# A change to a kernel

A Trainium2 kernel in raw Bass. Each change is traced through the code before it is run; then its result is given, and at the end why.

## The inputs

From the reference program:

~~~python
D_MODEL = 1024
BATCH = 1
SEQ = 256
DEPTH = 1
HEAD_DIM = 64
Q_BLOCK = 128
RMS_EPS = 1e-6
NEG_INF = -1e30
FORCE_SCORE = 1e9
N_BUCKETS = 32
BUCKET_EXACT = 16
BUCKET_MAX_DIST = 2048
A_HEADS = 4
A_CMP_LEN = 32
A_CMP_STRIDE = 16
A_PHI_HIDDEN = 128
A_SEL_BLOCK = 64
A_SEL_TOPK = 16
A_WINDOW = 512
B_GROUPS = ((128, 1), (512, 4), (2048, 16))
B_HEADS_PER_GROUP = 2
B_HEADS = B_HEADS_PER_GROUP * len(B_GROUPS)
C_HEADS = 4
D_HEADS = 4
D_Q_LORA = 256
D_KV_LORA = 128
D_NOPE = 64
D_ROPE = 32
D_VDIM = 64
ROPE_THETA = 10000.0
D_FF = 2816
FFN_CONV_WIDTH = 3
N_BRANCHES = 4
IN_SPLITS = (
    A_HEADS * HEAD_DIM,
    6 * HEAD_DIM,
    3 * A_HEADS,
    3 * B_HEADS * HEAD_DIM,
    3 * C_HEADS * HEAD_DIM,
    C_HEADS,
    D_Q_LORA,
    D_KV_LORA,
    D_ROPE,
)
D_IN = sum(IN_SPLITS)
A_OUT = A_HEADS * HEAD_DIM
B_OUT = B_HEADS_PER_GROUP * HEAD_DIM
C_OUT = C_HEADS * HEAD_DIM
D_OUT = D_HEADS * D_VDIM
DEPTH_2 = 2
CHUNK = 64
N_MEM = 256
EPS = 1e-6
IDX_HEADS = 8
def setup_inputs(seed=0):
    out = dict(first_inputs(seed))
    for name, value in second_inputs(seed + 1).items():
        if name != "x":
            out[name + "_2"] = value
    return out
def setup_inputs(seed=0):
    import zlib
    import numpy as np
    out = dict(_drawn_inputs(seed))
    spreads = {}
    factors = {'mla_q_norm': 3.219,
     'l0_ffn1_norm_2': 7.658,
     'l0_mix_norm_2': 3.895,
     'l0_a_q_norm_2': 8.0,
     'l0_a_k_norm_2': 8.0,
     'l0_idx_k_norm_2': 6.261,
     'l0_b_q_norm_2': 8.0,
     'l0_b_k_norm_2': 8.0,
     'l0_b_lq1_2': 8.0,
     'l0_b_lk1_2': 8.0,
     'l0_b_lq2_2': 21.416,
     'l0_b_subln_2': 8.0,
     'l0_mem_norm_2': 8.0,
     'l0_mem_src_norm_2': 8.0,
     'l0_mem_q_norm_2': 8.0,
     'l0_mem_k_norm_2': 8.0,
     'l0_ffn2_norm_2': 8.0,
     'l1_ffn1_norm_2': 8.0,
     'l1_mix_norm_2': 8.0,
     'l1_c_q_norm_2': 8.0,
     'l1_c_k_norm_2': 8.0,
     'l1_c_rel_bias_2': 4.272,
     'l1_mem_norm_2': 8.0,
     'l1_mem_src_norm_2': 8.0,
     'l1_mem_q_norm_2': 8.0,
     'l1_mem_k_norm_2': 8.0,
     'l1_ffn2_norm_2': 32.293,
     'l0_b_lk2_2': 8.0}
    for name, (base, spread) in spreads.items():
        noise = np.random.default_rng([zlib.crc32(name.encode()), seed]).standard_normal(out[name].shape)
        drawn = base * np.exp(spread * noise) if base else spread * noise
        out[name] = jnp.asarray(drawn.astype(out[name].dtype))
    for name, factor in factors.items():
        out[name] = (out[name] * factor).astype(out[name].dtype)
    return out
~~~

## The kernel

This version passes the check below. Parts that the changes do not touch are left out, as marked.

~~~python
import math
import numpy as np
import concourse.bass as bass
from concourse import mybir
F32 = mybir.dt.float32
F32R = mybir.dt.float32r
ACT = mybir.ActivationFunctionType
ALU = mybir.AluOpType
AX = mybir.AxisListType
P = 128
S = 256
NB = S // P
D = 1024
KT = D // P
DH = 64
FF = 2816
FT = FF // P
# ... lines 18 to 20 left out
HALF = 512
SLOT = 2048
RING = 4
# ... lines 24 to 46 left out
CONST = Columns(ident=P, upto=P, ones=P, causal=S, cmp_mask=30, cmp_valid=2, cos=2 * 16, sin=2 * 16)
TABLE = Columns(hot_rel=TOE, hot_t5=TOE, rel_mask=TOE)
PARAM = Columns(mla_q=2, mla_kv=1, a_q=1, a_k=1, idx_k=1, b_q=1, b_k=1, subln=1, c_q=1, c_k=1,
# ... lines 50 to 53 left out
def constants():
    c = np.zeros((P, CONST.n), np.float32)
    p = np.arange(P)
    CONST(c, "ident")[:] = np.eye(P)
# ... lines 58 to 84 left out
class Matrix:
    def __init__(self, first, count, width):
        self.first, self.count, self.width = first, count, width
        self.per = SLOT // width
        self.slots = -(-count // self.per)
    def slot(self, i):
        return self.first + i // self.per
    def offset(self, i):
        return i % self.per * self.width
# ... lines 94 to 102 left out
def first_in_columns():
# ... lines 104 to 115 left out
    rows = (h64(kv, 3) + h64(kv, 5) + list(range(640, 652)) + list(range(b + 768, b + 1152))
            + list(range(c + 512, c + 768)) + list(range(2572, 2576)) + list(range(2576, 2992)))
    return tiles, rows
# ... lines 119 to 122 left out
def stream_plan():
    plan = [("in_t", 15 * KT, P), ("in_n", 3 * KT, HALF), ("mla", 3, HALF), ("phi", 32, P)]
    for i in range(4):
        plan += [(f"branch{i}", 2 if i == 1 else 4, HALF), (f"gate{i}", 2 * KT, HALF)]
    plan += [("w_o", 2 * KT, HALF), ("up", FT * 2 * KT, P), ("down", 2 * FT, HALF)]
    for layer in range(2):
        plan += [(f"up1_{layer}", FT * 2 * KT, P), (f"down1_{layer}", 2 * FT, HALF)]
        if layer == 0:
            plan += [("even", 7 * KT, HALF), ("even_tail", KT, S), ("even_out", 2 * KT, HALF)]
        else:
            plan += [("odd", 6 * KT, HALF), ("odd_out", 2 * KT, HALF)]
        plan += [(f"wkv{layer}", 2 * KT, HALF), (f"wq{layer}", KT, HALF), (f"wo{layer}", 8, HALF)]
        plan += [(f"up2_{layer}", FT * 2 * KT, P), (f"down2_{layer}", 2 * FT, HALF)]
    out, first = {}, 0
    for name, count, width in plan:
        out[name] = Matrix(first, count, width)
        first += out[name].slots
    return out, first
def pack_stream(x):
    plan, slots = stream_plan()
    out = np.zeros((slots, P, SLOT), np.float32)
    def pairs(g, u):
        g, u = by_chunk(g, P), by_chunk(u, P)
        return [piece for f in range(FT) for piece in g[f * KT:(f + 1) * KT] + u[f * KT:(f + 1) * KT]]
    w_in = x["w_in"][0]
    tiles, rows = first_in_columns()
    pieces = {"in_t": by_chunk(w_in[:, tiles], P), "in_n": by_chunk(w_in[:, rows], HALF)}
    w1 = [x[n][0].reshape(32, DH, P) for n in ("nsa_phi_k_w1", "nsa_phi_v_w1")]
    pieces["phi"] = [np.concatenate([w[i] for w in w1], 0) for i in range(32)]
    pieces["mla"] = by_chunk(x["mla_w_uq"][0], HALF) + by_chunk(x["mla_w_ukv"][0], HALF)
    for i, n in enumerate("abcd"):
# ... lines 154 to 175 left out
    for name, m in plan.items():
        assert len(pieces[name]) == m.count, name
        for i, piece in enumerate(pieces[name]):
            at = m.offset(i)
            out[m.slot(i), :, at:at + piece.shape[1]] = piece
# ... lines 181 to 205 left out
def pack_rows(x):
    first = [x[n][0] for n in ("norm_attn_pre", "norm_ffn_pre", "norm_attn_post", "norm_ffn_post")]
    rest = [x[f"l{layer}_{n}_2"] for layer in range(2)
            for n in ("ffn1_norm", "mix_norm", "mem_src_norm", "mem_norm", "ffn2_norm")]
    return np.stack(first + rest)
# ... lines 211 to 213 left out
NAMES = ["squares_ready", "sums_ready", "means_ready", "roots_ready", "rows_scaled", "tiles_turned",
         "turned_by_act", "turned_by_dve", "highs_ready", "banks_filled", "drained_by_act", "drained_by_dve",
         "gates_ready", "hidden_ready", "convolved", "scores_ready", "logits_ready", "probs_ready",
         "probs_turned", "probs_copied", "out_ready", "out_taken", "inputs_ready", "partial_ready",
# ... lines 218 to 220 left out
        self.engine, self.sem, self.n = engine, sem, 0
    def __call__(self, instruction):
        self.n += 1
        instruction.then_inc(self.sem, 1)
        self.engine.wait_ge(self.sem, self.n)
class Core:
    def __init__(self, nc, stream):
        self.nc = nc
        self.plan, self.slots = stream_plan()
        self.stream = stream
        self.top = -(-nc.sbuf_base // 64) * 64
        self.limit = nc.sbuf_usable_end
        t = self.tile
        raw_at = self.top
        self.raw = t("raw", [P, RING, SLOT])
        self.low = self.over("low", [P, RING, SLOT], F32R, raw_at)
        self.high = t("high", [P, RING, SLOT], F32R)
        self.h = t("h", [P, NB, D])
        self.xh = t("xh", [P, KT, S], F32R)
        self.xl = t("xl", [P, KT, S], F32R)
# ... lines 241 to 248 left out
        self.t = t("t", [P, 24, S])
        self.oh = self.over("oh", [P, KT, S], F32R, turned)
        self.ol = self.over("ol", [P, KT, S], F32R, turned + KT * S * 4)
        xn = self.xn_at = self.top
        self.xn = t("xn", [P, NB, D])
        self.latent_h = self.over("latent_h", [P, 3, S], F32R, xn)
        self.latent_l = self.over("latent_l", [P, 3, S], F32R, xn + 3 * S * 4)
        self.forget = self.over("forget", [P, NB, 4, S], F32, xn)
        self.taken = self.over("taken", [P, NB, S], F32, xn)
        work = self.top
        self.logit = t("logit", [P, 2, 2, S])
        self.prob = t("prob", [P, 2, 2, S])
        self.prob_t = t("prob_t", [P, 2, 4, P])
        self.square = self.over("square", [P, 3, D], F32, work)
        self.bias = t("bias", [P, 16, S])
        self.gain = t("gain", [P, D])
        self.gain2 = t("gain2", [P, D])
        self.const = t("const", [P, CONST.n])
        self.param = t("param", [P, PARAM.n])
        self.stat = t("stat", [P, 80])
        self.nmax = t("nmax", [P, 64])
        self.den = t("den", [P, 64])
        self.rden = t("rden", [P, 64])
        self.small = t("small", [P, 192])
        self.ident = CONST(self.const, "ident")
        self.products = self.u[:, 1, 2600:3368].rearrange("p (b g h d) -> p b g h d", b=NB, g=3, h=2)
        self.bank = [nc.alloc_psum_tensor(f"bank{i}", [P, HALF], F32) for i in range(8)]
        sem = nc.alloc_semaphore
        self.slot_loaded = [sem(f"slot_loaded{i}") for i in range(RING)]
        self.high_split, self.low_split, self.slot_used = sem("high_split"), sem("low_split"), sem("slot_used")
# ... lines 279 to 281 left out
        self.act_next = self.dve_next = 0
        self.loads = 0
    def tile(self, name, shape, dtype=F32):
        size = int(np.prod(shape[1:])) * 4
        out = self.nc.alloc_sbuf_tensor_at(name, shape, dtype, offset=self.top)
        self.top += -(-size // 64) * 64
        assert self.top <= self.limit, (name, self.top, self.limit)
        return out
    def over(self, name, shape, dtype, at):
        return self.nc.alloc_sbuf_tensor_at(name, shape, dtype, offset=at)
    def split_high(self, act, last):
        for n in range(self.act_next, min(last + LEAD, self.slots - 1) + 1):
            act.wait_ge(self.slot_loaded[n % RING], 16 * (n // RING + 1))
            act.activation(self.high[:, n % RING, :], self.raw[:, n % RING, :], ACT.Copy).then_inc(self.high_split, 1)
            self.act_next = n + 1
    def split_low(self, dve, last):
        for n in range(self.dve_next, min(last + LEAD, self.slots - 1) + 1):
            dve.wait_ge(self.high_split, n + 1)
            dve.tensor_tensor(self.low[:, n % RING, :], self.raw[:, n % RING, :],
                              self.high[:, n % RING, :].bitcast(F32), ALU.subtract).then_inc(self.low_split, 1)
            self.dve_next = n + 1
    def piece(self, pe, m, i, width=None):
        if i % m.per == 0:
            pe.wait_ge(self.low_split, m.slot(i) + 1)
        at, r = m.offset(i), m.slot(i) % RING
        cut = slice(at, at + (width or m.width))
        return self.high[:, r, cut], self.low[:, r, cut]
    def release(self, instruction, m, i):
        if m.ends_slot(i):
# ... lines 311 to 313 left out
    def wait_output(self, engine, m, i, s, others):
        if m.ends_slot(i):
            engine.wait_ge(self.slot_used, m.slot(i) + 1)
        else:
            engine.wait_ge(s["banks_filled"], others)
def mm3(pe, out, left, right, start, stop):
    (lh, ll), (rh, rl) = left, right
    pe.matmul(out, lh, rh, start=start, stop=False)
    pe.matmul(out, lh, rl, start=False, stop=False)
    return pe.matmul(out, ll, rh, start=False, stop=stop)
def mm(pe, out, left, right, start, stop):
    return pe.matmul(out, left, right, start=start, stop=stop)
class Stage:
    def __init__(self, core):
        self.core = core
# ... lines 329 to 336 left out
class Setup(Stage):
# ... lines 338 to 341 left out
    def gpsimd(self, pool, s):
# ... lines 343 to 347 left out
        pool.dma_start(c.gain[:, :], self.dram["rows"][0:1, :].to_broadcast([P, D])).then_inc(c.loaded, 16)
# ... lines 349 to 354 left out
    def tensor(self, pe, s):
        c = self.core
        pe.wait_ge(c.loaded, 80)
        mm(pe, c.bank[0][0:10, 0:TOE], PARAM(c.param, "rel")[0:32], TABLE(self.table, "hot_rel")[0:32],
           True, True).then_inc(s["out_ready"], 1)
        mm(pe, c.bank[1][0:12, 0:TOE], PARAM(c.param, "t5")[0:32], TABLE(self.table, "hot_t5")[0:32],
# ... lines 361 to 373 left out
class Loads:
    def __init__(self, *pairs):
        self.pairs = pairs
    def start(self, core, pool):
        for dst, src in self.pairs:
            pool.dma_start(dst, src).then_inc(core.loaded, 16)
            core.loads += 1
    def finish(self, core, pool):
        pool.wait_ge(core.loaded, 16 * core.loads)
def spread(rows, wide):
    heads = rows.shape[0]
    return wide[0:heads], bass.AP(tensor=rows.tensor, offset=rows.offset, ap=[[TOE, heads], [0, P], [1, TOE]])
def toeplitz(wide, heads):
    return bass.AP(tensor=wide.tensor, offset=wide.offset + P - 1, ap=[[TOE - 1, P], [P * TOE, heads], [1, S]])
class Turn(Stage):
    def __init__(self, core, segments, groups, loads=None):
# ... lines 390 to 392 left out
        for src, *_ in segments:
            self.at.append(cols)
            cols += src.shape[1]
        self.cols = cols
        assert cols <= 80
        self.by = [("act", "dve") if g[3] == "pair" else (("act",) if i % 2 == 0 else ("dve",))
                   for i, g in enumerate(groups)]
    def drained(self, engine, g):
        return sum(engine in b for b in self.by[:g + 1])
    def gpsimd(self, pool, s):
        if self.loads:
            self.loads.start(self.core, pool)
            self.loads.finish(self.core, pool)
    def tensor(self, pe, s):
        c = self.core
        for g, (need, sources, width, kind, dst, gain) in enumerate(self.groups):
# ... lines 409 to 415 left out
            for j, src in enumerate(sources):
                last = pe.transpose(c.bank[g % 4][0:width, j * P:(j + 1) * P], src, self.core.ident)
            last.then_inc(s["tiles_turned"], 1)
    def scalar(self, act, s):
        c = self.core
        for i, (src, dst, gain, factor) in enumerate(self.segments):
            if i >= 3:
                act.wait_ge(s["sums_ready"], i - 2)
            h, w = src.shape[1], src.shape[2]
            sq = c.square[:, i % 3, 0:h * w].rearrange("p (h w) -> p h w", w=w)
            act.activation(sq, src, ACT.Square).then_inc(s["squares_ready"], 1)
# ... lines 427 to 429 left out
        for g, (need, sources, width, kind, dst, gain) in enumerate(self.groups):
            if "act" not in self.by[g]:
                continue
# ... lines 433 to 435 left out
            if gain is None:
                i = act.activation(out, ps, ACT.Copy)
            else:
                i = act.activation(out, ps, ACT.Copy, scale=gain)
            i.then_inc(s["turned_by_act"], 1)
    def vector(self, dve, s):
        c = self.core
        step = Steps(dve, s["dve_step"])
        for i, (src, dst, gain, factor) in enumerate(self.segments):
            h, w = src.shape[1], src.shape[2]
# ... lines 446 to 450 left out
        for i, (src, dst, gain, factor) in enumerate(self.segments):
            h, w = src.shape[1], src.shape[2]
# ... lines 453 to 460 left out
        for i, (src, dst, gain, factor) in enumerate(self.segments):
            h, w = src.shape[1], src.shape[2]
            dst = src if dst is None else dst
            r = c.stat[:, self.at[i]:self.at[i] + h]
            if gain is not None:
                m = dve.scalar_tensor_tensor(dst[:, 0, :], src[:, 0, :], r, gain, ALU.mult, ALU.mult)
            elif h == 1:
                m = dve.tensor_scalar(dst[:, 0, :], src[:, 0, :], r, None, ALU.mult)
            else:
                m = dve.tensor_tensor(dst, src, r.unsqueeze(2).to_broadcast([P, h, w]), ALU.mult)
            m.then_inc(s["rows_scaled"], 1)
        for g, (need, sources, width, kind, dst, gain) in enumerate(self.groups):
            if "dve" not in self.by[g]:
                continue
            ps = c.bank[g % 4][0:width, 0:len(sources) * P].rearrange("p (n q) -> p n q", q=P)
            dve.wait_ge(s["tiles_turned"], g + 1)
            if kind == "pair":
                dve.wait_ge(s["turned_by_act"], self.drained("act", g))
                hi = dst[0].bitcast(F32)
                if gain is None:
# ... lines 481 to 483 left out
            elif gain is None:
# ... lines 485 to 488 left out
def norm_turn(core, src, gain, dst_h, dst_l, loads=None, norm=True):
    segments, groups = [], []
    for b in range(NB):
        rows = src[:, b:b + 1, :]
        if norm:
            segments.append((rows, core.xn[:, b:b + 1, :], gain, 1.0))
        rows = core.xn[:, b, :] if norm else src[:, b, :]
# ... lines 496 to 501 left out
    def __init__(self, core, name, tiles, loads=None):
        super().__init__(core)
        self.m, self.tiles, self.loads = core.plan[name], tiles, loads
        self.last = [(t + 1) * KT - 1 for t in range(tiles)]
# ... lines 506 to 534 left out
class Project(Stage):
    def __init__(self, core, x, jobs, loads=None):
# ... lines 537 to 544 left out
    def tensor(self, pe, s):
        c = self.core
        xh, xl = self.x
        for n, (m, i0, kts, width, dst) in enumerate(self.jobs):
# ... lines 549 to 563 left out
        for n, (m, i0, kts, width, dst) in enumerate(self.jobs):
# ... lines 565 to 569 left out
        for n, (m, i0, kts, width, dst) in enumerate(self.jobs):
# ... lines 571 to 573 left out
class Residual(Stage):
    def __init__(self, core, name, x, kts, factor=1.0, gain=None, loads=None):
# ... lines 576 to 581 left out
    def tensor(self, pe, s):
        c, m = self.core, self.m
        xh, xl = self.x
        for k in range(self.kts):
            self.input_wait(pe, s, k)
            for half in range(2):
                i = 2 * k + half
                w = c.piece(pe, m, i)
                for b in range(NB):
                    cut = slice(b * P, (b + 1) * P)
                    last = mm3(pe, c.bank[4 + 2 * b + half][:, :], (xh[:, k, cut], xl[:, k, cut]), w,
# ... lines 593 to 596 left out
    def scalar(self, act, s):
        c = self.core
        c.split_high(act, self.m.slot(self.m.count - 1))
        if self.gain is None:
            return
        act.wait_ge(c.slot_used, self.m.slot(self.m.count - 1) + 1)
# ... lines 603 to 608 left out
    def vector(self, dve, s):
        c = self.core
        c.split_low(dve, self.m.slot(self.m.count - 1))
        step = Steps(dve, s["dve_step"])
        dve.wait_ge(c.slot_used, self.m.slot(self.m.count - 1) + 1)
        if self.gain is not None:
# ... lines 615 to 621 left out
        for b in range(NB):
            for half in range(2):
                ps = c.bank[4 + 2 * b + half][:, :]
                cut = slice(half * HALF, (half + 1) * HALF)
                if self.gain is None:
# ... lines 627 to 631 left out
class Ffn(Residual):
    def __init__(self, core, up, down, factor=1.0, gain=None, conv=False, loads=None):
        super().__init__(core, down, (core.hh, core.hl), FT, factor, gain, loads)
        self.up, self.conv = core.plan[up], conv
    def tensor(self, pe, s):
        c = self.core
        for f in range(FT):
            if f >= 4:
                pe.wait_ge(s["hidden_ready"], f - 3)
            for part in range(2):
                for k in range(KT):
                    i = (2 * f + part) * KT + k
                    last = mm3(pe, c.bank[f % 4][:, part * S:(part + 1) * S], c.piece(pe, self.up, i),
                               (c.xh[:, k, :], c.xl[:, k, :]), k == 0, k == KT - 1)
# ... lines 646 to 649 left out
    def buffers(self, f):
        c = self.core
        gate, value = c.square[:, 0, (f % 2) * HALF:(f % 2) * HALF + S], c.square[:, 0, (f % 2) * HALF + S:(f % 2 + 1) * HALF]
        return gate, value, c.square[:, 1, (f % 2) * S:(f % 2 + 1) * S], c.square[:, 2, (f % 2) * S:(f % 2 + 1) * S]
    def scalar(self, act, s):
        c = self.core
        w = PARAM(c.param, "conv_w").rearrange("p (j f) -> p j f", j=3)
        bias = PARAM(c.param, "conv_b")
        for f in range(FT):
            c.split_high(act, self.up.first + f)
            ps = c.bank[f % 4]
            gate, value, silu, product = self.buffers(f)
            act.wait_ge(c.slot_used, self.up.first + f + 1)
            if f >= 2:
                act.wait_ge(s["gates_ready"], f - 1)
            if self.conv:
                act.activation(gate, ps[:, 0:S], ACT.Identity, bias=bias[:, f:f + 1], scale=w[:, 2, f:f + 1])
                act.activation(value, ps[:, S:HALF], ACT.Identity, bias=bias[:, FT + f:FT + f + 1],
                               scale=w[:, 2, FT + f:FT + f + 1]).then_inc(s["partial_ready"], 1)
# ... lines 669 to 675 left out
    def vector(self, dve, s):
# ... lines 677 to 679 left out
        for f in range(FT):
            c.split_low(dve, self.up.first + f)
            ps = c.bank[f % 4]
            gate, value, silu, product = self.buffers(f)
            if self.conv:
                dve.wait_ge(s["partial_ready"], f + 1)
                for j in (1, 0):
                    back = 2 - j
                    for part, buf, col in ((0, gate, f), (1, value, FT + f)):
                        i = dve.scalar_tensor_tensor(buf[:, back:S], ps[:, part * S:(part + 1) * S - back],
                                                     w[:, j, col:col + 1], buf[:, back:S], ALU.mult, ALU.add)
                        if j == 1 or part == 0:
# ... lines 692 to 698 left out
            dve.tensor_tensor(product, silu, value if self.conv else ps[:, S:HALF], ALU.mult)\
# ... lines 700 to 704 left out
class Merge(Stage):
    TILES = ((0, 1), (2,), (3, 4), (5, 6))
    def tensor(self, pe, s):
        c = self.core
        for n in range(4):
            branch, gate = c.plan[f"branch{n}"], c.plan[f"gate{n}"]
# ... lines 711 to 713 left out
            for half in range(2):
                for j, k in enumerate(kts):
                    i = half * len(kts) + j
                    w = c.piece(pe, branch, i)
                    for b in range(NB):
                        cut = slice(b * P, (b + 1) * P)
                        last = mm3(pe, c.bank[4 + 2 * half + b][:, :], (c.oh[:, k, cut], c.ol[:, k, cut]), w,
                                   j == 0, j == len(kts) - 1)
                    c.release(last, branch, i)
            for half in range(2):
                for k in range(KT):
                    i = half * KT + k
                    w = c.piece(pe, gate, i)
                    for b in range(NB):
                        cut = slice(b * P, (b + 1) * P)
                        last = mm3(pe, c.bank[2 * half + b][:, :], (c.xh[:, k, cut], c.xl[:, k, cut]), w,
                                   k == 0, k == KT - 1)
                    c.release(last, gate, i)
    def scalar(self, act, s):
        c = self.core
        for n in range(4):
            gate = c.plan[f"gate{n}"]
            for half in range(2):
                c.split_high(act, gate.first + 2 * half + 1)
                act.wait_ge(c.slot_used, gate.first + 2 * half + 2)
# ... lines 739 to 744 left out
    def vector(self, dve, s):
        c = self.core
        step = Steps(dve, s["dve_step"])
        for n in range(4):
            gate = c.plan[f"gate{n}"]
            for half in range(2):
                c.split_low(dve, gate.first + 2 * half + 1)
# ... lines 752 to 762 left out
class Unit:
    def __init__(self, q, k, v, parts, scale, dv, finish, cols, bias=None, minus=False, extra=None):
        self.q, self.k, self.v, self.parts, self.scale, self.dv = q, k, v, parts, scale, dv
        self.finish, self.cols, self.bias, self.minus, self.extra = finish, cols, bias, minus, extra
        self.n, self.nk = len(q), sum(parts)
class Attention(Stage):
    def __init__(self, core, units, before=None, loads=None):
        super().__init__(core)
        self.units, self.before, self.loads = units, before, loads
    def gpsimd(self, pool, s):
        if self.loads:
            self.loads.start(self.core, pool)
            self.loads.finish(self.core, pool)
    def scores(self, i):
        u = self.units[i]
        return self.core.bank[i % 2][:, :].rearrange("p (n k) -> p n k", n=2)[:, 0:u.n, 0:u.nk]
    def tensor(self, pe, s):
        c, units = self.core, self.units
        def score(i):
            u = units[i]
            if i >= 2:
                pe.wait_ge(s["logits_ready" if units[i - 2].bias is not None else "probs_ready"], i - 1)
            ps = self.scores(i)
            for j in range(u.n):
                last = mm(pe, ps[:, j, :], u.q[j], u.k[j], True, True)
            last.then_inc(s["scores_ready"], 1)
        score(0)
        score(1)
        for i, u in enumerate(units):
            pe.wait_ge(s["probs_ready"], i + 1)
            if i >= 2:
                pe.wait_ge(s["probs_copied"], i - 1)
            for j in range(u.n):
                for t, size in enumerate(u.parts):
                    at = (j * len(u.parts) + t) * P
                    last = pe.transpose(c.bank[2 + i % 2][0:size, at:at + P],
                                        c.prob[:, i % 2, j, t * P:t * P + size], c.ident)
            last.then_inc(s["probs_turned"], 1)
            if i + 2 < len(units):
                score(i + 2)
            pe.wait_ge(s["probs_copied"], i + 1)
            if i >= 2:
                pe.wait_ge(s["out_taken"], i - 1)
            for j in range(u.n):
                for t, size in enumerate(u.parts):
                    last = mm(pe, c.bank[4 + i % 2][:, j * u.dv:(j + 1) * u.dv],
                              c.prob_t[0:size, i % 2, j * len(u.parts) + t, :], u.v[j][t],
                              t == 0, t == len(u.parts) - 1)
            last.then_inc(s["out_ready"], 1)
    def scalar(self, act, s):
        c, units = self.core, self.units
        c.split_high(act, -LEAD)
        def exp(i):
            u = units[i]
            act.wait_ge(s["logits_ready"], i + 1)
            if i >= 2:
                act.wait_ge(s["probs_turned"], i - 1)
            for j in range(u.n):
                src, scale = (c.logit[:, i % 2, j, 0:u.nk], 1.0) if u.bias is not None else (self.scores(i)[:, j, :], u.scale)
                col = u.cols.start + j * (u.cols.step or 1)
                last = act.activation(c.prob[:, i % 2, j, 0:u.nk], src, ACT.Exp, bias=c.nmax[:, col:col + 1],
                                      scale=scale, accum_out=c.den[:, col:col + 1])
            last.then_inc(s["probs_ready"], 1)
        exp(0)
        for i, u in enumerate(units):
            if i + 1 < len(units):
                exp(i + 1)
            act.wait_ge(s["probs_turned"], i + 1)
            if i >= 2:
                act.wait_ge(s["out_ready"], i - 1)
            size, tiles = u.parts[0], u.n * len(u.parts)
            act.activation(c.prob_t[0:size, i % 2, 0:tiles, :],
                           c.bank[2 + i % 2][0:size, 0:tiles * P].rearrange("p (n q) -> p n q", q=P),
                           ACT.Copy).then_inc(s["probs_copied"], 1)
    def vector(self, dve, s):
        c, units = self.core, self.units
        step = Steps(dve, s["dve_step"])
        def logits(i):
            u = units[i]
            dve.wait_ge(s["scores_ready"], i + 1)
            if i >= 2:
                dve.wait_ge(s["probs_ready"], i - 1)
            ps = self.scores(i)
            if u.bias is None:
                step(dve.tensor_reduce(c.nmax[:, u.cols], ps, AX.X, ALU.max, negate=True))
                dve.tensor_scalar(c.nmax[:, u.cols], c.nmax[:, u.cols], u.scale, None, ALU.mult)\
                   .then_inc(s["logits_ready"], 1)
                return
            t = c.logit[:, i % 2, 0:u.n, 0:u.nk]
            step(dve.scalar_tensor_tensor(t, ps, u.scale, u.bias, ALU.mult, ALU.subtract if u.minus else ALU.add))
            if u.extra is not None:
                step(dve.tensor_tensor(t, t, u.extra, ALU.add))
            dve.tensor_reduce(c.nmax[:, u.cols], t, AX.X, ALU.max, negate=True).then_inc(s["logits_ready"], 1)
        logits(0)
        for i, u in enumerate(units):
            if i + 1 < len(units):
                logits(i + 1)
            dve.wait_ge(s["out_ready"], i + 1)
            if i:
                dve.wait_ge(s["out_taken"], i)
            ps = c.bank[4 + i % 2][:, 0:u.n * u.dv].rearrange("p (n d) -> p n d", n=u.n)
            u.finish(dve, step, u, ps).then_inc(s["out_taken"], 1)
def scaled(core, dst, factor=None, add=False):
    def finish(dve, step, u, ps):
        r = core.rden[:, u.cols]
        step(dve.reciprocal(r, core.den[:, u.cols]))
        if factor is not None:
            step(dve.tensor_tensor(r, r, factor, ALU.mult))
        if not add:
            return dve.tensor_tensor(dst, ps, r.unsqueeze(2).to_broadcast([P, u.n, u.dv]), ALU.mult)
        for j in range(u.n):
            col = u.cols.start + j * (u.cols.step or 1)
            last = dve.scalar_tensor_tensor(dst[:, j, :], ps[:, j, :], core.rden[:, col:col + 1], dst[:, j, :],
                                            ALU.mult, ALU.add)
        return last
    return finish
def kept(core, dst):
    return lambda dve, step, u, ps: dve.tensor_copy(dst, ps)
class Compress(Stage):
    def __init__(self, core):
        super().__init__(core)
        c = core
        self.m = c.plan["phi"]
        free = c.u[:, 0, 2600:3720]
        self.x = free[:, 0:512].rearrange("p (l c) -> p l c", c=16)
        self.xh = c.over("blocks_h", [P, 32, 16], F32R, c.xn_at)
        self.xl = c.over("blocks_l", [P, 32, 16], F32R, c.xn_at + 512 * 4)
# ... lines 890 to 892 left out
        self.lf = free[:, 560:568].rearrange("p (b h) -> p b h", b=NB)
        self.t1 = free[:, 576:584].rearrange("p (b h) -> p b h", b=NB)
        self.t2 = free[:, 592:600].rearrange("p (b h) -> p b h", b=NB)
        self.cq = free[:, 608:616].rearrange("p (b h) -> p b h", b=NB)
        self.spread = c.square[:, 0, :].rearrange("p (b h q) -> p b h q", b=NB, h=4)
        self.gates = core.small[:, 96:96 + 24].rearrange("p (b g) -> p b g", b=NB)
        self.cmp_gates = core.small[:, 128:136].rearrange("p (b h) -> p b h", b=NB)
    def tensor(self, pe, s):
# ... lines 901 to 909 stand in the diff
        upto, ones = CONST(c.const, "upto"), CONST(c.const, "ones")
        mm(pe, c.bank[2][:, 0:4], upto, self.lf[:, 0, :], True, True)
        mm(pe, c.bank[2][:, 4:8], ones, self.lf[:, 0, :], True, False)
        mm(pe, c.bank[2][:, 4:8], upto, self.lf[:, 1, :], False, True).then_inc(s["scores_ready"], 1)
        for h in range(4):
            ps = c.bank[3 + h // 2][:, (h % 2) * S:(h % 2 + 1) * S]
            mm(pe, ps[:, 0:P], self.spread[:, 0, h, :], upto, True, True)
            mm(pe, ps[:, P:S], self.spread[:, 0, h, :], ones, True, False)
            last = mm(pe, ps[:, P:S], self.spread[:, 1, h, :], upto, False, True)
        last.then_inc(s["scores_ready"], 1)
        pe.wait_ge(s["gates_ready"], 1)
        mm(pe, c.bank[5][:, 0:16], PARAM(c.param, "w2k"), self.g[:, 0, :], True, True)
        mm(pe, c.bank[6][0:16, 0:DH], self.g[:, 1, :], PARAM(c.param, "w2v"), True, True).then_inc(s["out_ready"], 1)
    def scalar(self, act, s):
        c = self.core
        act.wait_ge(s["convolved"], 1)
        act.activation(self.xh[:, :, :], self.x, ACT.Copy).then_inc(s["highs_ready"], 1)
        c.split_high(act, self.m.first + self.m.slots - 1)
# ... lines 928 to 930 left out
        step(act.activation(self.t2, self.t2, ACT.Exp, scale=-1.0))
        act.activation(self.t2, self.t2, ACT.Ln, bias=1.0).then_inc(s["means_ready"], 1)
# ... lines 933 to 935 left out
        act.wait_ge(c.slot_used, self.m.first + self.m.slots)
        act.activation(self.g[:, 0, :], c.bank[0][:, 0:16], ACT.Gelu_apprx_tanh)
        act.activation(self.g[:, 1, :], c.bank[1][:, 0:16], ACT.Gelu_apprx_tanh).then_inc(s["gates_ready"], 1)
    def vector(self, dve, s):
# ... lines 940 to 944 left out
        for part in range(2):
            cut = slice(16 * part, 16 * part + 16)
            last = dve.tensor_tensor(self.x[:, cut, 0:15], tok[:, :, part:part + 15],
# ... lines 948 to 950 left out
        dve.tensor_tensor(self.xl[:, :, :], self.x, self.xh[:, :, :].bitcast(F32), ALU.subtract)\
           .then_inc(s["inputs_ready"], 1)
        bias = PARAM(c.param, "f_bias")
        for b in range(NB):
            last = dve.tensor_tensor(self.t1[:, b, :], c.u[:, b, 780:784], bias, ALU.add)
        last.then_inc(s["sums_ready"], 1)
        c.split_low(dve, self.m.first + self.m.slots - 1)
# ... lines 958 to 969 left out
        for b in range(NB):
            nk = (b + 1) * P
            for h in range(4):
                ps = c.bank[3 + h // 2][:, (h % 2) * S:(h % 2) * S + nk]
                dve.scalar_tensor_tensor(c.forget[:, b, h, 0:nk], ps, self.cq[:, b, h:h + 1], causal[:, S - nk:S],
# ... lines 975 to 1004 left out
class Dilated(Stage):
    def __init__(self, core, kept_products, base):
# ... lines 1007 to 1010 left out
        self.nm, self.den = shape(c.nmax[:, cut]), shape(c.den[:, cut])
# ... lines 1012 to 1016 left out
    def scalar(self, act, s):
        act.wait_ge(s["inputs_ready"], 1)
        for b in range(NB):
            last = act.activation(self.e[:, b], self.e[:, b], ACT.Exp)
        last.then_inc(s["probs_ready"], 1)
    def vector(self, dve, s):
# ... lines 1023 to 1029 left out
        dve.wait_ge(s["probs_ready"], 1)
# ... lines 1031 to 1048 left out
class Select(Stage):
    def __init__(self, core, q, k, weights):
# ... lines 1051 to 1054 left out
        self.score = c.square[:, 1, 0:HALF].rearrange("p (b k) -> p b k", b=NB)
        self.best = c.square[:, 1, HALF:HALF + 16].rearrange("p (b k) -> p b k", b=NB)
        self.w = c.square[:, 2, 0:16].rearrange("p (b h) -> p b h", b=NB)
        self.units = [(b, pair) for b in range(NB) for pair in ((0, 2), (1, 3), (4, 6), (5, 7))]
    def tensor(self, pe, s):
        c = self.core
        for i, (b, pair) in enumerate(self.units):
            nk = (b + 1) * P
            if i >= 2:
                pe.wait_ge(s["probs_ready"], i - 1)
            for j, h in enumerate(pair):
                last = mm(pe, c.bank[i % 2][:, j * S:j * S + nk], self.q(h)[:, b * P:(b + 1) * P],
                          self.k(h)[:, 0:nk], True, True)
            last.then_inc(s["scores_ready"], 1)
    def scalar(self, act, s):
        c = self.core
        for i, (b, pair) in enumerate(self.units):
            nk = (b + 1) * P
# ... lines 1073 to 1075 left out
            ps = c.bank[i % 2][:, :].rearrange("p (j k) -> p j k", j=2)[:, :, 0:nk]
            act.activation(self.relu[:, i % 2, :, 0:nk], ps, ACT.Relu, scale=DH ** -0.5)\
               .then_inc(s["probs_ready"], 1)
    def vector(self, dve, s):
# ... lines 1080 to 1083 left out
        for i, (b, pair) in enumerate(self.units):
            nk = (b + 1) * P
            dve.wait_ge(s["probs_ready"], i + 1)
            for j, h in enumerate(pair):
                r, score, w = self.relu[:, i % 2, j, 0:nk], self.score[:, b, 0:nk], self.w[:, b, h:h + 1]
                if i % 4 == 0 and j == 0:
                    step(dve.tensor_scalar(score, r, w, None, ALU.mult))
                else:
                    m = dve.scalar_tensor_tensor(score, r, w, score, ALU.mult, ALU.add)
# ... lines 1093 to 1096 left out
        for b in range(NB):
            nk = (b + 1) * P
            score = self.score[:, b, 0:nk]
# ... lines 1100 to 1104 left out
class Lambda(Stage):
    def vector(self, dve, s):
# ... lines 1107 to 1113 left out
        dve.wait_ge(s["probs_ready"], 1)
# ... lines 1115 to 1118 left out
    def scalar(self, act, s):
        c = self.core
        act.wait_ge(s["sums_ready"], 1)
        act.activation(c.small[:, 146:148], c.small[:, 144:146], ACT.Exp).then_inc(s["probs_ready"], 1)
# ... lines 1123 to 1138 left out
def first_units(c, compress):
    units = []
    rel = c.bias
    pairs = ((0, 2), (1, 3))
    for b in range(NB):
        nk, parts = (b + 1) * P, [P] * (b + 1)
        keys, qs = slice(0, nk), block_cut(b)
        for pair in pairs:
            q = [half(c.t, h, qs) for h in pair]
            rows = slice((pair[0] % 2) * DH, (pair[0] % 2 + 1) * DH)
# ... lines 1149 to 1162 left out
    for b in range(NB):
        nk, parts = (b + 1) * P, [P] * (b + 1)
# ... lines 1165 to 1175 left out
    for b in range(NB):
        nk, parts = (b + 1) * P, [P] * (b + 1)
# ... lines 1178 to 1198 left out
def memory_stages(c, layer, dram, next_gain):
# ... lines 1200 to 1210 left out
    for b in range(NB):
        for n, at in enumerate((0, D)):
            rows = u[:, b, at:at + HALF]
# ... lines 1214 to 1216 left out
    units = []
# ... lines 1218 to 1240 left out
def first_mixer(c, dram):
# ... lines 1242 to 1251 left out
    for b in range(NB):
        q, kv = u[:, b, 784:1040], u[:, b, 1040:1168]
        segments += [(q.unsqueeze(1), None, None, 1.0), (kv.unsqueeze(1), None, None, 1.0)]
        for tile, rows, g in ((0, q[:, 0:P], "mla_q"), (1, q[:, P:2 * P], "mla_q"), (2, kv, "mla_kv")):
            col = PARAM(c.param, g)[:, tile % 2:tile % 2 + 1]
# ... lines 1257 to 1271 left out
    units, base = first_units(c, compress)
# ... lines 1273 to 1276 left out
def even_mixer(c, dram):
# ... lines 1278 to 1283 left out
    for b in range(NB):
# ... lines 1285 to 1287 left out
        for at, tiles, t0, gain, need in ((0, 4, 0, "a_q", 1), (512, 4, 4, "a_k", 1), (1024, 4, 8, None, 1),
                                          (3584, 1, 12, "idx_k", 2), (1536, 4, 13, "b_q", 3), (2048, 4, 17, "b_k", 3)):
            col = PARAM(c.param, gain) if gain else None
# ... lines 1291 to 1294 left out
    units = []
    for b in range(NB):
        nk, parts = (b + 1) * P, [P] * (b + 1)
# ... lines 1298 to 1305 left out
        for pair in ((0, 1), (2, 3)):
            for part in range(2):
                at, heads = 2 * len(units), slice(pair[0], pair[0] + 2)
                rows = slice(part * DH, (part + 1) * DH)
# ... lines 1310 to 1318 left out
def odd_mixer(c, dram):
# ... lines 1320 to 1323 left out
    for b in range(NB):
        for n, gain in enumerate(("c_q", "c_k")):
            rows = u[:, b, n * D:(n + 1) * D]
# ... lines 1327 to 1329 left out
    units = []
    for b in range(NB):
        nk, parts = (b + 1) * P, [P] * (b + 1)
# ... lines 1333 to 1362 left out
        after = [(g2, row("l1_ffn1")), (c.bias[:, 0:16, :], toeplitz(dram["band_wide"], 16))] if layer == 0 else []
# ... lines 1364 to 1368 left out
def program(nc, dram, out):
    core = Core(nc, dram["stream"])
# ... lines 1371 to 1374 left out
    def meet(engine, n):
        engine.drain().then_inc(core.stage_done, 1)
        engine.wait_ge(core.stage_done, 4 * (n + 1))
        engine.nop(nofuse=True)
    with nc.Block() as block:
# ... lines 1380 to 1403 left out
        def _(sp):
            for n in range(core.act_next):
                if n >= RING:
                    sp.wait_ge(core.slot_used, n - RING + 1)
                sp.dma_start(core.raw[:, n % RING, :], core.stream[n]).then_inc(core.slot_loaded[n % RING], 16)
# ... lines 1409 to 1427 left out
~~~

## The check

Each version is built for the chip and then run in the instruction-level simulator with its race detector on. The run must end, and the outputs must be finite and agree with the reference within bounds. A version can fail by a data race, a semaphore race, a deadlock, NaN or inf, wrong values, a read of memory that it has not written, or a refusal by the build. The simulator fills memory that was never written with NaN and refuses most reads of bytes that still belong to an earlier tile.

## Change 1, to the kernel above

~~~diff
--- before.py
+++ after.py
@@ -901,9 +901,10 @@
         c = self.core
         pe.wait_ge(s["inputs_ready"], 1)
         for l in range(32):
-            wh, wl = c.piece(pe, self.m, l)
+            c.piece(pe, self.m, l)
+            w = c.raw[:, self.m.slot(l) % RING, self.m.offset(l):self.m.offset(l) + P]
             for part, rows in ((0, slice(0, DH)), (1, slice(DH, P))):
-                last = mm3(pe, c.bank[part][:, 0:16], (wh[rows], wl[rows]), (self.xh[rows, l, :], self.xl[rows, l, :]),
+                last = mm(pe, c.bank[part][:, 0:16], w[rows], self.x[rows, l, :],
                            l == 0, l == 31)
             c.release(last, self.m, l)
         pe.wait_ge(s["partial_ready"], 1)
~~~

### Trace

1. The diff has one hunk, in `Compress.tensor`.
 - `wh, wl = c.piece(...)` becomes a bare `c.piece(pe, self.m, l)`; its wait stays and its two views are dropped.
 - A new `w` views `c.raw` at ring slot `self.m.slot(l) % RING`, columns `offset(l)` to `offset(l)+P`.
 - `mm3` over (`wh`,`wl`) and (`xh`,`xl`) becomes a single `mm` of `w[rows]` and `self.x[rows, l, :]`, still into banks 0 and 1, columns 0:16.
 - Start and stop flags, `c.release` and the semaphores are unchanged.

2. Indices. In `stream_plan`, `in_t` has 120 pieces at 16 per slot, so slots 0 to 7. `in_n` has 24 at 4 per slot, so 8 to 13. `mla` takes 14. `phi` has 32 pieces of width 128 at 16 per slot, so slots 15 and 16.
 - l=0: slot 15, ring 3, columns 0:128.
 - l=15: slot 15, columns 1920:2048.
 - l=16: slot 16, ring 0, columns 0:128.
 - l=31: slot 16, columns 1920:2048.
 These match what `piece` computes, and all lie inside SLOT=2048.

3. Operand legality. `w[rows]` is 64 partitions by 128 columns in fp32, starting at partition 0 or 64. `self.x[rows, l, :]` is 64 by 16 in fp32 on the same partitions. The output is 128 by 16 in fp32, inside one bank. fp32 `mm` is already used on `w2k` and `self.g`. Both start partitions are legal row-tile starts, and the two parts go to different banks, so the row-tile rule the Trainium skill gives for PSUM is kept. This closes.

4. The moving operand: is `self.x` written before PE reads it? DVE writes it ahead of the `xl` subtract, which itself reads `self.x` and increments `inputs_ready`. PE waits for `inputs_ready` at 1. A later writer of `free[:, 0:512]` would now be a hazard; the printed neighbours start at columns 560, 576, 592 and 608. Lines 890 to 892 are left out. No printed line overwrites `x` during the loop.

5. Ordering on the ring. `piece` at l=0 waits for `low_split` at 16, and at l=16 for 17. A reload of ring 3 waits in `sp` for `slot_used`, which `release` raises from the last matmul of a slot. That last matmul now reads `raw` rather than `high` and `low`, but the Trainium skill's TensorE page says matmuls start and complete in program order, so the release still covers every read. No unordered access appears, and the increment count is the same, so `wait_ge(c.slot_used, first + slots)` on ScalarE is still met.

6. Which bytes does `raw` hold when PE reads it? The constructor sets `raw_at = self.top`, then `self.raw = t("raw", [P, RING, SLOT])`, then `self.low = self.over("low", [P, RING, SLOT], F32R, raw_at)`. Both tensors have the same shape, 4-byte elements and offset, so `low` is laid exactly over `raw`. `split_low` writes `self.low[:, r, :]` from `self.raw[:, r, :]` minus `self.high[:, r, :]`: an in-place subtraction.

7. Run for slot 15. The DMA fills ring 3 with weights (load count 15//4+1=4, wait value 64). ScalarE copies them rounded to `high` and makes `high_split` 16. DVE waits for 16, replaces the same ring bytes with weight minus rounded weight, and makes `low_split` 16. PE waits for exactly that 16 and only then reads `raw`. On every schedule, therefore, `w` holds the rounding residual. Slot 16 in ring 0 behaves alike with 17.

8. Is this a refused read? The bytes were written through `low`, in place, by a completed and awaited instruction, and the tensors are overlaid deliberately at a fixed address. The bytes are initialised and finite, so neither NaN nor an unwritten read follows.

9. Consequence. Banks 0 and 1 receive residual times x, a small fraction of the intended sum. The first factor of the old product, `high`, which carries nearly all the weight, is no longer used. `act.activation(self.g..., ACT.Gelu_apprx_tanh)` then gives values near zero, and `w2k` and `w2v` turn these into nearly zero compressed keys and values. The compressed attention of branch A would score almost uniformly over its keys and add almost nothing. Everything stays finite.

10. Weighing. Shapes, banks, waits and releases hold. The certain fault is the aliasing of `low` over `raw` combined with the `low_split` wait: the weights are gone before PE reads them. The forecast is finite but wrong output. The only route to a pass is a bound loose enough to miss the loss of the compressed branch.

Verdict before the run: it gives wrong values (chance of passing: 4 in 100).

### Result

The version read memory that it had not written, or went out of bounds.

~~~text
RuntimeError: Attempt to read data for sbuf tensor raw_49 (id: 6) accessed memory that's potentially conflicting with
  - low_50 (line 291, 
~~~

## Trying a fix

Steps 6 and 7 hold the fault: `raw_49` is `raw`, and `low_50` is `low`, allocated in `over` at line 291, where the message is cut. The `phi` slots 15 and 16 must keep their bytes under `raw` while `low_split` still counts them.

~~~diff
--- before.py
+++ after.py
@@ -298,6 +298,11 @@
         for n in range(self.dve_next, min(last + LEAD, self.slots - 1) + 1):
             dve.wait_ge(self.high_split, n + 1)
-            dve.tensor_tensor(self.low[:, n % RING, :], self.raw[:, n % RING, :],
-                              self.high[:, n % RING, :].bitcast(F32), ALU.subtract).then_inc(self.low_split, 1)
+            phi = self.plan["phi"]
+            if phi.first <= n < phi.first + phi.slots:
+                last_split = dve.tensor_copy(self.raw[:, n % RING, :], self.raw[:, n % RING, :])
+            else:
+                last_split = dve.tensor_tensor(self.low[:, n % RING, :], self.raw[:, n % RING, :],
+                                               self.high[:, n % RING, :].bitcast(F32), ALU.subtract)
+            last_split.then_inc(self.low_split, 1)
             self.dve_next = n + 1
     def piece(self, pe, m, i, width=None):
~~~

For slots 15 and 16 the copy writes each fp32 word back onto itself, so `raw` keeps the weights and `low` is never written there. `low_split` keeps its count, and `slot_used` still guards the reload. No space is added. The remaining risks are an overwrite of `self.x` by a left-out line, a refusal of the in-place copy, and a bound that the changed rounding misses. All three look small. Chance of passing: 86 in 100.

The patched version passed the check.

The pass confirms that the refusal is gone, that `self.x` holds its values long enough and that the outputs stay within bounds; the patched version was not run on a chip. It cures the fault, because PE now reads the loaded weights. The change and the ring's order are kept. ScalarE's rounded copy of slots 15 and 16 into `high` and the printed writes of `self.xh` and `self.xl` remain, though the new matmul reads none of them.

## Why change 1 failed

The rule is the check's own: most reads of bytes that still belong to another tensor laid over them, this matmul's among them, are refused. Before the change PE took each slot through the views `piece` returns, in `high` and `low`, so its name matched the last writer until the next DMA.

A chip would be harmed too (not run): the code shows that PE would multiply the residuals instead of the weights.

The trace in hindsight. Steps 6 and 7 found the real cause, the overlay together with the `low_split` wait. Step 8 went wrong: "The bytes were written through `low`, in place ... The bytes are initialised and finite" was taken to settle the refusal, because the overlay is deliberate. Initialised bytes answer only the NaN question. Whose bytes they are is a separate question, and `low` was their last writer.

The overlay itself is no fault, as the passing kernel shows. There ScalarE and DVE read a slot as `raw` before `low` is written, and PE reads it as `low` afterwards. The patched version keeps the overlay and passes too.

Step 9's wrong values describe what a machine without that check would compute; the simulator stopped before any output could be compared. Step 10 inherited the error. The slot numbers and semaphore values in steps 2 and 7 recount correctly.

To carry over. When a change makes an engine read one of two overlaid tensors, find under which name the bytes were last written before that read. If it was the other name, this simulator refuses most such reads, a matmul's as here among them, before any wrong value can be compared.
